# A change to a kernel

A Trainium2 kernel in Tile. Each change is traced through the code before it is run; then its result is given, and at the end why.

## The inputs

From the reference program:

~~~python
D_MODEL = 2048
BATCH = 1
SEQ = 256
DEPTH = 1
DEC_BATCH = 8
DEC_SEQ = 1
PAST_LEN = 2048
PAGE_SIZE = 128
D_MIX = D_MODEL
D_A = D_MIX // 2
D_B = D_MIX - D_A
H_A = 4
DK = D_A // H_A
DV = D_A // H_A
G_B = 8
CONV_W = 3
D_FF = 5504
CHUNK = 64
GATE_CAP = 15.0
EPS = 1e-6
D_IN_TOT = 4 * D_A + 2 * H_A + 3 * D_B
kernel_name = "hymba_mlstm_shortconv_macaron_step"
_drawn_inputs = setup_inputs
def setup_inputs(seed: int = 0) -> dict:
    key = jax.random.key(seed)
    ks = iter(jax.random.split(key, 32))
    f32 = jnp.float32
    def nrm(shape, scale):
        return jax.random.normal(next(ks), shape, f32) * scale
    def gain(shape):
        return 1.0 + nrm(shape, 0.05)
    b_in = jax.random.normal(next(ks), (DEPTH, H_A), f32) * 0.1
    b_fg = 3.0 + jax.random.normal(next(ks), (DEPTH, H_A), f32) * 0.1
    return {
        "x_prompt": nrm((BATCH, SEQ, D_MODEL), 1.0),
        "x_sample": nrm((DEC_BATCH, DEC_SEQ, D_MODEL), 1.0),
        "state_mlstm_C": nrm((DEPTH, DEC_BATCH, H_A, DK, DV), 0.1),
        "state_mlstm_n": nrm((DEPTH, DEC_BATCH, H_A, DK), 0.1),
        "state_mlstm_m": nrm((DEPTH, DEC_BATCH, H_A), 1.0),
        "state_conv": nrm((DEPTH, DEC_BATCH, CONV_W - 1, D_B), 1.0),
        "norm_ffn1": gain((DEPTH, D_MODEL)),
        "ffn1_gate": nrm((DEPTH, D_MODEL, D_FF), D_MODEL ** -0.5),
        "ffn1_up": nrm((DEPTH, D_MODEL, D_FF), D_MODEL ** -0.5),
        "ffn1_down": nrm((DEPTH, D_FF, D_MODEL), D_FF ** -0.5),
        "norm_mix": gain((DEPTH, D_MODEL)),
        "w_in": nrm((DEPTH, D_MODEL, D_IN_TOT), D_MODEL ** -0.5),
        "b_gates": jnp.concatenate([b_in, b_fg], axis=-1),
        "conv_w": nrm((DEPTH, CONV_W, D_B), CONV_W ** -0.5),
        "conv_b": nrm((DEPTH, D_B), 0.02),
        "norm_mlstm": gain((DEPTH, D_A)),
        "norm_conv": gain((DEPTH, D_B)),
        "w_out": nrm((DEPTH, D_MIX, D_MODEL), D_MIX ** -0.5),
        "norm_ffn2": gain((DEPTH, D_MODEL)),
        "ffn2_gate": nrm((DEPTH, D_MODEL, D_FF), D_MODEL ** -0.5),
        "ffn2_up": nrm((DEPTH, D_MODEL, D_FF), D_MODEL ** -0.5),
        "ffn2_down": nrm((DEPTH, D_FF, D_MODEL), D_FF ** -0.5),
        "norm_final": gain((D_MODEL,)),
    }
def setup_inputs(seed=0):
    import zlib
    import numpy as np
    out = dict(_drawn_inputs(seed))
    spreads = {}
    factors = {'conv_b': 4.82, 'norm_mlstm': 3.775, 'norm_ffn2': 3.65}
    for name, (base, spread) in spreads.items():
        noise = np.random.default_rng([zlib.crc32(name.encode()), seed]).standard_normal(out[name].shape)
        drawn = base * np.exp(spread * noise) if base else spread * noise
        out[name] = __import__('jax').numpy.asarray(drawn.astype(out[name].dtype))
    for name, factor in factors.items():
        out[name] = (out[name] * factor).astype(out[name].dtype)
    return out
~~~

## The kernel

This version passes the check below. Parts that the changes do not touch are left out, as marked.

~~~python
from contextlib import ExitStack
import concourse.bass as bass
import concourse.tile as tile
from concourse import mybir
from concourse.masks import make_identity
from concourse._compat import with_exitstack
F32 = mybir.dt.float32
F32R = mybir.dt.float32r
F16 = mybir.dt.float16
BF16 = mybir.dt.bfloat16
AF = mybir.ActivationFunctionType
ALU = mybir.AluOpType
D = 2048
KB = D // 128
SEQ = 256
NS = 8
T = SEQ + NS
DFF = 5504
NFB = DFF // 128
HALVES = (range(0, 22), range(22, NFB))
DA = 1024
NH = 4
HD = 256
EPS = 1e-6
CAP = 15.0
WK = 8
WIDE = 16
# ... lines 28 to 30 left out
SEEN = 16
SUMS = (2.0**20, 2.0**60)
SQUARES = (2.0, 2.0**29)
NSTAT = 224
SPANS = [slice(128, T), slice(0, 128)]
# ... lines 36 to 48 stand in the diff
PAIR_RATIO, TOKEN_RATIO = 2.0**6, 2.0**16
V_N1, V_MIX, V_N2, V_FIN = 0, 16, 32, 48
V_ML, V_NC, V_CB, V_CW = 64, 72, 80, 88
NV = 112
Q, K, V, O, GB, GC, XC = (8 * i for i in range(7))
# ... lines 54 to 56 left out
    return [GC + cb, XC + cb, GB + cb]
MIX_ORDER = "h0 c0 h1 c1 c2 h2 c3 c4 h3 c5 c6 c7 o0 o1 o2 o3 o4 o5 o6 o7".split()
def mix_blocks(item):
    n = int(item[1])
    return {"h": head_blocks, "c": conv_blocks, "o": lambda ob: [O + ob]}[item[0]](n)
# ... lines 62 to 76 stand in the diff
            for j in blocks:
                if sevens and j in GU_SEVEN[layer]:
                    beside((layer, "gu", j), gu[j], KB)
                elif j >= first:
                    add((layer, "g", j), gu[j, 0], KB)
                    add((layer, "u", j), gu[j, 1], KB)
            b0, b1 = blocks[0], blocks[-1] + 1
            for db in range(0, KB, 2):
                both = d[db : db + 2][:, :, b0:b1, :]
                if sevens and db // 2 in DOWN_SEVEN[layer, half]:
                    beside((layer, "dd", half, db), both, b1 - b0)
                else:
                    for i in range(2):
# ... lines 90 to 108 stand in the diff
    return plan
def hymba_step(tc: tile.TileContext, a: dict):
    nc = tc.nc
    with tc.tile_pool(name="shared", bufs=1) as pool:
        bad = pool.tile([1, 1], mybir.dt.int32, name="bad")
        ident = pool.tile([128, 128], F32, name="ident")
        beyond = pool.tile([128, SEQ], F32, name="beyond")
# ... lines 116 to 121 left out
        with tc.If(again == 0, preferred_fallthrough_block=False, label="held") as held:
            pass
        with held.Else():
            step(tc, a, shared)
@with_exitstack
def step(ctx: ExitStack, tc: tile.TileContext, a: dict, shared, bad=None):
    nc = tc.nc
    ident, beyond = shared
    PSUM = bass.MemoryType.PSUM
    half_size = bad is not None
# ... lines 132 to 138 stand in the diff
    hpool = ctx.enter_context(tc.tile_pool(name="hpool", bufs=1))
    xpool = ctx.enter_context(tc.tile_pool(name="xpool", bufs=1))
    wpool = ctx.enter_context(tc.tile_pool(name="wpool", bufs=3))
    tmp = ctx.enter_context(tc.tile_pool(name="tmp", bufs=2))
    psum = ctx.enter_context(tc.tile_pool(name="psum", bufs=4, space=PSUM))
    vecs = const.tile([128, NV], F32, name="vecs")
    h = []
    hpair, hfour = [], []
    for kb in range(0, KB, 4):
        t = hpool.tile([128, 4, T], F32, name=f"h{kb}", tag=f"h{kb}")
        hfour.append(t)
# ... lines 150 to 164 left out
    if half_size:
        for _ in range(WARM):
            idle = psum.tile([128, 512], F32, tag="ps", name="idle", bufs=8)
            nc.tensor.matmul(idle[:, :128], ones16, ones16, start=True, stop=True)
    zeros = const.tile([128, SEQ], F32, name="zeros")
    nc.vector.memset(zeros, 0.0)
    rs, eps = {}, {}
    for n, g in ((D, 1.0 / (sw * sx)), (D, 1.0), (HD, 1.0), (128, 1.0)):
        rs[n, g] = s = (g / (2.0 * n)) ** (1.0 / 3.0)
        eps[n, g] = const.tile([128, 1], F32, name=f"eps{n}_{g}")
        nc.vector.memset(eps[n, g], EPS / (s * s))
# ... lines 176 to 181 stand in the diff
        nc.gpsimd.affine_select(
            beyond, beyond, pattern=[[1, SEQ]], compare_op=ALU.is_gt, fill=0.0, base=0,
            channel_multiplier=-1,
        )
    plan = weight_plan(a, half_size)
    ready = []
    def high(dst, src, scale=1.0):
        if half_size or not isinstance(scale, float):
            nc.scalar.activation(dst, src, AF.Copy, scale=scale)
        else:
            nc.scalar.copy(dst, src)
    def low(dst, src, hi, scale=1.0):
        hi = hi if half_size else hi.bitcast(F32)
        if half_size or not isinstance(scale, float):
            nc.vector.scalar_tensor_tensor(
                dst, src, scale, hi, op0=ALU.mult, op1=ALU.subtract
            )
        else:
            nc.vector.tensor_tensor(dst, src, hi, op=ALU.subtract)
# ... lines 201 to 212 stand in the diff
            parts = wpool.tile([128, WK, 2, 128], PART, tag="w", name="w", bufs=AHEAD + 1)
            raw = raw[:, :, :m]
        if key == "four":
            n = n // several * several
            raw, parts = raw[:, :n], parts[:, :n]
            nc.sync.dma_start(raw.rearrange("p (f k) m -> p f k m", f=several), src)
            pairs = [(raw, parts[:, :, 0], parts[:, :, 1])]
        elif several > 1:
            raw, parts = raw[:, : several * n], parts[:, : several * n]
            nc.sync.dma_start(raw.rearrange("p (g k) m -> p g k m", g=several), src)
            pairs = [(raw, parts[:, :, 0], parts[:, :, 1])]
        else:
            raw, both = raw[:, :n], parts[:, :n]
            nc.sync.dma_start(raw, src)
            pairs = [(raw, both[:, :, 0, :m], both[:, :, 1, :m])]
            if half_size and key == "gates":
                pairs = [
                    (raw[:, :, 32 * g : 32 * g + 16], *(both[:, :, i, 16 * g : 16 * g + 16] for i in range(2)))
                    for g in range(2)
                ]
        lows = []
        for src, h_, l_ in pairs:
# ... lines 235 to 244 stand in the diff
                low(*x)
            ready.append(tile_)
            if tile_[0][1] in ("gu", "dd"):
                sums.append(weight_sums(parts, tile_[3]))
        held.clear()
    sums, spool, rings = [], [None], []
    def small():
        if not rings:
            raws, parts = [], []
            for g in range(2):
                t = spool[0].tile([128, 16 * TH], F32, tag=f"g{g}", name=f"raw{g}")
# ... lines 256 to 264 left out
    def weight_sums(w, n):
# ... lines 266 to 268 left out
        bc = w[:, 1 : 2 * n - 1].rearrange("p (g k) h m -> p g k h m", g=2)[:, :, 0 : 2 * m - 1 : 2]
# ... lines 270 to 276 left out
    def at(delta, fn, *args):
        agenda.setdefault(int(seq[0]) + delta, []).append((fn, args))
    def tick(step=None):
        if step is None:
            seq[0] = int(seq[0]) + 1
        else:
            seq[0] += step
        for fn, args in agenda.pop(seq[0], []):
            fn(*args)
    def bank():
        return psum.tile([128, 512], F32, tag="ps", name="ps", bufs=8)
    def three(ps, wh, wl, xk, first, last):
# ... lines 289 to 322 stand in the diff
        even, odd = (x.rearrange("p (n e) s t -> p e n s t", e=2)[:, e] for e in (0, 1))
        for n, a_, b_, op in (
            (0, odd[:, :, :, left], odd[:, :, :, right], ALU.subtract),
            (1, even[:, :, :, right], odd[:, :, :, right], ALU.subtract),
            (2, out[:, 0], even[:, :, :, right], ALU.add),
            (3, even[:, :, :, left], out[:, 2], ALU.subtract),
# ... lines 329 to 335 stand in the diff
        count, k0 = len(order), 0
        def correct(ps, w, x, first, last):
# ... lines 338 to 348 stand in the diff
            last = k0 + n == count
            for ps, hi, lo in ((one, hi0, lo0), (other, hi1, lo1)):
                for i in range(n):
                    nc.tensor.matmul(
                        ps[:, :T], hi[:, i], xs[i][:, 0], start=(k0 + i == 0), stop=False
# ... lines 354 to 360 stand in the diff
                for i in range(n // 2):
                    first = k0 + i == 0
                    end = last and i == n // 2 - 1 and f in (2, 5, 6)
                    e, o = 2 * i, 2 * i + 1
                    t = forms[k0 // 2 + i]
                    a_, b_, c_ = (hi0[:, e], lo0[:, e]), (hi0[:, o], lo0[:, o]), (hi1[:, e], lo1[:, e])
                    w = (a_, b_, c_, *((s[:, f, i, 0], s[:, f, i, 1]) for f in (1, 0, 2, 3)))[f]
                    ps, rhs, own = (
                        (one[:, left], xs[e][:, :, left], False),
                        (one[:, spare], xs[o][:, :, left], False),
                        (other[:, left], t[:, 3], False),
                        (more[:, TH : 2 * TH], t[:, 0], True),
                        (more[:, 2 * TH : 3 * TH], t[:, 1], False),
                        (more[:, left], t[:, 2], False),
                        (one[:, right], xs[e][:, :, right], False),
# ... lines 376 to 394 stand in the diff
            nc.vector.tensor_tensor(z[:, 1], other[:, :T], z[:, 1], op=ALU.subtract)
            nc.vector.tensor_reduce(
                twins[:, :, next(twin)], y[:, 1:4:2, TH - SEEN :],
                axis=mybir.AxisListType.X, op=ALU.add, apply_absolute_value=True,
            )
        return z, rest
# ... lines 401 to 410 stand in the diff
                    nc.tensor.matmul(
                        ps[32 * c : 32 * c + 32], w[:, k + c, :32],
# ... lines 413 to 458 stand in the diff
        return ps
    def products_by_span(keys, x, order, spans):
        if len(spans) == 1:
            for key in keys:
                yield key, spans[0], product(key, x, order)
            return
        held = {key: [] for key in keys}
        for _ in range(len(ready) + len(plan)):
            if not ready:
                fetch()
            tile_ = ready.pop(0)
            held[tile_[0]].append(tile_)
            fetch()
        for cols in spans:
            for key in keys:
# ... lines 474 to 480 stand in the diff
                            k == len(order) - 1,
                        )
                        k += 1
                    if n_ == 0:
                        tick(0.5)
                yield key, cols, ps
    def products4(x, ahead, squares):
        ps = [bank()[:, :T] for _ in range(4)]
        ahead(FIRST[0])
        fetch()
        for g, (k0, nk, j0, nj) in enumerate(FIRST):
            if g + 1 < len(FIRST):
                ahead(FIRST[g + 1])
# ... lines 494 to 507 stand in the diff
                        nc.tensor.matmul(
                            ps[j0 + j], w[:, nk * j + k, :], x[k0 + k][:, part, :],
                            start=(k0 + k + n == 0), stop=(k0 + k == KB - 1 and n == 2),
                        )
        return ps
    def t264(tag, bufs=2, p=128):
        return tmp.tile([p, T], F32, tag=tag, name=tag, bufs=bufs)
    def split(dst, src, scale):
        high(dst[:, 0, :], src, scale)
        low(dst[:, 1, :], src, dst[:, 0, :], scale)
# ... lines 518 to 528 left out
    def watch(ps, rows=None, scalar=False):
        if half_size:
            j, n = len(stats), ps.shape[-1]
            stats.append(j)
            for r in rows or [slice(0, 128)]:
                if scalar:
                    seen = tmp.tile([128, SEEN], F32, tag="seen", name="seen", bufs=2)
                    nc.scalar.activation(
                        seen[r], ps[r, n - SEEN : n], AF.Abs, accum_out=stat[r, j : j + 1]
                    )
                    continue
                nc.vector.tensor_reduce(
                    stat[r, j : j + 1], ps[r, n - SEEN : n], axis=mybir.AxisListType.X,
                    op=ALU.add, apply_absolute_value=True,
                )
# ... lines 544 to 551 left out
    def watch_tokens(z, j):
        sq = tmp.tile([128, 2, T], BF16, tag="yc", name="tokens", bufs=2)
        nc.scalar.activation(sq, z, AF.Square)
        def rest():
# ... lines 556 to 563 left out
    def judge_pairs(pairs):
        one, other = pairs[:, 0], pairs[:, 1]
        n = one.shape[-1]
        ok = tmp.tile([128, 3, n], F32, tag="okp", name="okp", bufs=1)
# ... lines 568 to 573 left out
        nc.vector.memset(ok[:, 2], 1.0)
        nc.vector.scalar_tensor_tensor(
            ok[:, 2, :3], squares[:, 0::2], TOKEN_RATIO, squares[:, 1::2], op0=ALU.mult,
            op1=ALU.is_ge,
        )
        nc.vector.scalar_tensor_tensor(
            ok[:, 2, 3:7], downs[:, 0], TOKEN_RATIO, downs[:, 1], op0=ALU.mult, op1=ALU.is_ge
        )
        all_ok = const.tile([128, 1], F32, name=f"verdict{len(verdicts)}")
        nc.vector.tensor_reduce(all_ok, ok, axis=mybir.AxisListType.XY, op=ALU.min)
# ... lines 584 to 590 stand in the diff
        )
        all_ok = const.tile([128, 1], F32, name=f"verdict{len(verdicts)}")
        nc.vector.tensor_reduce(all_ok, ok, axis=mybir.AxisListType.X, op=ALU.min)
        verdicts.append(all_ok)
    def rsqrt(out, ssum, n, g=1.0, later=False):
# ... lines 596 to 598 left out
        def part(tag):
            if narrow:
                return tmp.tile([128, NS], F32, tag=tag + "8", name=tag + "8", bufs=2)
# ... lines 602 to 606 left out
        def newton():
# ... lines 608 to 614 left out
            nc.vector.scalar_tensor_tensor(
                out, q[:, :w], 3.0 * n * s * s, y[:, :w], op0=ALU.add, op1=ALU.mult
# ... lines 617 to 620 left out
    def column_sums(*src):
        ps = bank()[:, : src[0].shape[-1]]
        for i, s in enumerate(src):
            nc.tensor.matmul(ps, ones, s, start=(i == 0), stop=(i == len(src) - 1))
        return ps
# ... lines 626 to 632 stand in the diff
        def cut(self, kb):
            g, i = kb // WK, kb % WK
            if i == 0:
                self.groups.append(
                    xpool.tile([128, WK, 2, T], PART, tag=f"x{g}", name=f"x{self.tag}{g}")
                )
            x = self.groups[g][:, i]
            gain = gains[:, self.col + kb : self.col + kb + 1]
            if half_size and self.col == V_N1 and kb == 0:
                nc.vector.tensor_scalar(
                    x[:, 0, :], h[0], vecs[:, self.col : self.col + 1], sx, op0=ALU.mult,
# ... lines 644 to 658 stand in the diff
            side.tensor_tensor(sq, h[kb], h[kb], op=ALU.mult)
            if new:
                self.acc = sq
            else:
                side.tensor_tensor(self.acc, self.acc, sq, op=ALU.add)
        def square_pairs(self, pool, pairs):
            for i in pairs:
                if i % 4 == 0:
                    self.four = pool.tile([128, 4, 2, T], F32, tag=f"f{i // 4}", name=f"sq{i}")
                sq = self.four[:, i % 4]
                nc.scalar.activation(sq, hpair[i], AF.Square)
# ... lines 670 to 690 left out
        def finish(self, *rest):
# ... lines 692 to 695 left out
            self.ssum = column_sums(self.acc, *rest)
            rsqrt(self.r, self.ssum, D, 1.0 / (sw * sx))
            at(2, watch_norm, self.ssum)
    def ffn(layer, norm, done, start=None, end=None):
        with ExitStack() as stack:
            apool = stack.enter_context(tc.tile_pool(name=f"act_{norm.tag}", bufs=1))
            norm.fpool = fpool = stack.enter_context(
                tc.tile_pool(name=f"forms_{norm.tag}", bufs=1)
            )
            early = {}
            sevens = GU_SEVEN[layer] if half_size else []
# ... lines 707 to 714 stand in the diff
                        [128, min(WK, len(HALVES[0]) - i), 2, T], PART, tag=f"a{g}", name=f"a{g}"
                    )
                act[j] = t = groups[g][:, i % WK]
# ... lines 718 to 724 stand in the diff
                if half_size and i in (WK - 1, 2 * WK - 1, n - 1):
                    at(2, act_form, g, groups[g][:, : min(WK, n - WK * g)])
            groups, act_forms = {}, {}
            def act_form(g, x):
                n = x.shape[1] // 2
                room = min(WK, len(HALVES[0]) - WK * g) // 2
                t = spool[0].tile([128, 4, room, 2, TH], PART, tag=f"g{g}", name=f"g{g}")[:, :, :n]
                token_sums(t, x)
                act_forms[g] = [t[:, :, i] for i in range(n)]
            def by_seven(j, i):
                z, rest = join(product_pair((layer, "gu", j), norm.x, norm.forms, range(KB)))
# ... lines 736 to 747 stand in the diff
                act = {}
                def block(i, j):
                    nonlocal first
                    pg = gate_up(j, "g")
# ... lines 752 to 757 stand in the diff
                    sg = t264("tb")
                    nc.scalar.activation(sg, zg, AF.Silu)
                    pu = gate_up(j, "u")
                    zu = t264("tc")
                    nc.vector.tensor_tensor(zu, pu, norm.r, op=ALU.mult)
# ... lines 763 to 768 stand in the diff
                    if first and start is not None:
                        ps4 = start(lambda *pairs: norm.square_pairs(fpool, pairs))
                        for n, ps in enumerate(ps4):
                            early[n // 2, "gu"[n % 2]] = ps
# ... lines 773 to 780 stand in the diff
                        continue
                    block(i, j)
                apart = 2 if half == 1 and end is not None else 0
                scale = 0.5 / (sw * sa[layer])
                def joined(half, db, z, rest):
                    rest()
                    nc.vector.scalar_tensor_tensor(
                        hpair[db // 2], z, scale, hpair[db // 2], op0=ALU.mult, op1=ALU.add
                    )
                    if half == 1:
# ... lines 791 to 794 left out
                for db in range(0, KB - apart, 2):
                    if half_size and db // 2 in DOWN_SEVEN[layer, half]:
                        forms = [x for g in range(3) for x in act_forms[g]]
                        ps = product_pair((layer, "dd", half, db), act, forms, list(blocks))
                        at(1, joined, half, db, *join(ps))
                        continue
                    for i in (db, db + 1):
                        final = half_size and i == KB - 1 and half == 1
                        if final:
                            lag[0] = False
# ... lines 805 to 811 stand in the diff
                        )
                        if half == 1:
                            done(i)
                        watch(ps, scalar=True)
                lag[0] = False
                release()
                if apart:
                    keys = [(layer, "d", half, db) for db in range(KB - apart, KB)]
                    end(keys, act, list(blocks), scale)
    n1 = Norm("1", V_N1)
    def ahead(part):
        k0, n, j0, _ = part
# ... lines 824 to 833 left out
    mix(tc, a, nm, n2, h, dict(
        const=const, tmp=tmp, psum=psum, ident=ident, ones=ones, zeros=zeros, vecs=vecs, bg=bg,
        product=product, product_beside=product_beside, products2=products2, split=split, rsqrt=rsqrt, column_sums=column_sums, t264=t264,
        bank=bank, at=at, tick=tick, queue=queue, side=side,
        beyond=beyond, half_size=half_size,
        watch=watch, high=high, low=low, PART=PART, s3=s3,
# ... lines 840 to 844 left out
    def gained(kb, cols):
        gain = vecs[:, V_FIN + kb : V_FIN + kb + 1]
# ... lines 847 to 850 left out
    def scaled(k0, n, cols, dma):
# ... lines 852 to 855 left out
    def end(keys, act, order, scale):
# ... lines 857 to 863 left out
        for key, cols, ps in products_by_span(keys, act, order, spans):
            db = key[-1]
            t = h[db][:, cols]
            nc.vector.scalar_tensor_tensor(t, ps, scale, t, op0=ALU.mult, op1=ALU.add)
            sq = t264("sq")[:, : cols.stop - cols.start]
# ... lines 869 to 879 left out
        for c in late:
            scaled(KB - 4, 4, c, nc.sync)
        newton()
    early = []
    def judge_early():
        early.append(len(stats))
        judge(stat[:, : early[0]], SUMS)
        judge(squares, SQUARES)
        judge(twins.rearrange("p g n -> p (g n)"), SUMS)
        judge_pairs(twins)
# ... lines 890 to 896 stand in the diff
            ok[:, 1], late, SUMS[1], ok[:, 0], op0=ALU.is_le, op1=ALU.mult, accum_out=count
        )
        ps = bank()[:1, :1]
        for i, v in enumerate(verdicts):
            nc.tensor.matmul(ps, v, ones[:, :1], start=(i == 0), stop=False)
        nc.tensor.matmul(ps, count, ones[:, :1], start=False, stop=True)
        return ps, 128.0 * (len(verdicts) + n) - 0.5
    if half_size:
        at(2 * NFB + 2 * KB - 4, judge_early)
# ... lines 906 to 917 left out
    for k0, n, dma in ((8, 4, nc.sync), (12, 2, nc.scalar), (14, 2, nc.sync)):
        scaled(k0, n, cols, dma)
def mix(tc, a, nm, n2, h, e):
    nc = tc.nc
    const, tmp, psum, vecs, zeros, ones = (
        e["const"], e["tmp"], e["psum"], e["vecs"], e["zeros"], e["ones"])
    ident, bg = e["ident"], e["bg"]
    product, split, rsqrt, column_sums, t264 = (
        e["product"], e["split"], e["rsqrt"], e["column_sums"], e["t264"])
    bank, at, tick, queue, side = e["bank"], e["at"], e["tick"], e["queue"], e["side"]
    watch, high, low, PART = e["watch"], e["high"], e["low"], e["PART"]
    all_k = range(KB)
    def project(b, out=None, tag="ta"):
        ps = product(("in", b), nm.x, all_k)
        z = out if out is not None else t264(tag)
        nc.vector.tensor_tensor(z, ps, nm.r, op=ALU.mult)
# ... lines 934 to 942 left out
    mp = inner.enter_context(tc.tile_pool(name="mixp", bufs=1))
# ... lines 944 to 947 left out
    if e["half_size"]:
# ... lines 949 to 956 left out
        beside = e["product_beside"]("gates", nm.x)
        parts = t264("tb")
# ... lines 959 to 974 left out
    rows = mp.tile([8, 2 * HD], F32, tag="r", name="rows")
    rows = rows[:4].rearrange("p (j t) -> p j t", j=2)
# ... lines 977 to 1042 left out
        nc.scalar.activation(em, ms, AF.Exp, scale=-1.0)
# ... lines 1044 to 1050 left out
    class Head:
        def __init__(self, hd):
# ... lines 1053 to 1089 left out
                at(5 + 1.5 * n, self.sample_update, n)
                at(6 + 1.5 * n, self.sample_terms, n)
                at(6.5 + 1.5 * n, self.sample_output, n)
            at(12.5, self.squares)
            at(13.5, self.norm)
# ... lines 1095 to 1102 stand in the diff
        def mask_log_f(self):
            self.ex = []
            for sb in range(2):
                w = SEQ - 128 * sb
                x = mp.tile([128, w], F32, tag=f"ex{sb}", name="ex", bufs=2)
                if e["half_size"]:
                    nc.gpsimd.affine_select(
                        x, self.bc[:, 0, 128 * sb :], pattern=[[1, w]], compare_op=ALU.is_gt,
# ... lines 1111 to 1188 left out
        def size(self):
            self.den = mp.tile([128, 2], F32, tag="den", name="den", bufs=2)
            for tb, po in enumerate(self.po):
                nc.scalar.activation(self.den[:, tb : tb + 1], po[:, HD : HD + 1], AF.Abs)
# ... lines 1193 to 1195 left out
        def spread(self):
            self.ss = ss = mp.tile([128, 2], F32, tag="ss", name="ss", bufs=2)
            for tb, po in enumerate(self.po):
                junk = mp.tile([128, HD], F32, tag="jkh", name="jkh")
                nc.scalar.activation(
                    junk, po[:, :HD], AF.Square, scale=self.den[:, tb : tb + 1],
                    accum_out=ss[:, tb : tb + 1],
                )
# ... lines 1204 to 1291 left out
        def sample_update(self, n):
            rb, c = self.rb[n], self.c[n]
            for b in range(2):
                col = SEQ + 2 * n + b
# ... lines 1296 to 1309 left out
        def sample_output(self, n):
            for b in range(2):
                col = SEQ + 2 * n + b
# ... lines 1313 to 1317 left out
        def squares(self):
            self.sq = mp.tile([128, 2, NS], F32, tag="sq8", name="sq8")
            nc.scalar.activation(self.sq, ha[self.hd][:, :, SEQ:T], AF.Square)
        def norm(self):
# ... lines 1322 to 1324 left out
        def scale(self):
# ... lines 1326 to 1330 left out
    class Conv:
# ... lines 1332 to 1355 left out
        def col(self, j):
# ... lines 1357 to 1376 left out
        def scale(self):
            self.newton()
            col = vecs[:, V_NC + self.cb : V_NC + self.cb + 1]
# ... lines 1380 to 1384 left out
        def low(self):
# ... lines 1386 to 1421 left out
    with tc.tile_pool(name="x3a", bufs=1, reuse_waits="tile") as x3p:
# ... lines 1423 to 1433 left out
        order = list(range(8, 16)) + list(range(8))
        for db, ps in enumerate(e["products2"]([("out", 0), ("out", 1)], x3, order)):
            result(db, ps)
        for db in range(2, KB):
# ... lines 1438 to 1465 left out
    order = list(range(8, 16)) + list(range(8))
# ... lines 1467 to 1494 left out
    got = run_bass_kernel_spmd(nc, [feed], core_ids=[0]).results[0]
# ... lines 1496 to 1511 left out
~~~

## The check

Each version is built for the chip and then run in the instruction-level simulator with its race detector on. The run must end, and the outputs must be finite and agree with the reference within bounds. A version can fail by a data race, a semaphore race, a deadlock, NaN or inf, wrong values, a read of memory that it has not written, or a refusal by the build. The simulator fills memory that was never written with NaN and refuses most reads of bytes that still belong to an earlier tile. Tile gives a tile its slot at its first write; tiles of one tag take their slots in the order in which the code first writes them, while other ready work may be reordered; a deadlock over slots is found when the kernel is built.

## Change 1, to the kernel above

~~~diff
--- before.py
+++ after.py
@@ -36,13 +36,14 @@
 BRANCHING = [getattr(mybir.EngineType, e) for e in ("SP", "Activation", "PE", "DVE")]
 FIRST = [(k, 1, 0, 4) for k in range(4)]
 FIRST += [(k, 2, j, 2) for k in range(4, KB, 2) for j in (0, 2)]
+def spread(b0, b1, n):
+    return [b0 + i for i in range(b1 - b0) if (i + 1) * n // (b1 - b0) > i * n // (b1 - b0)]
 GU_SEVEN = {
-    n: [b0 + i for b0, b1 in ((first, 21), (22, NFB - 1)) for i in range(b1 - b0) if i % 5 in (0, 2, 3)]
-    for n, first in (("1", 7), ("2", 3))
+    "1": spread(7, 21, 9) + spread(22, NFB - 1, 13), "2": spread(4, 21, 10) + spread(22, NFB - 1, 13),
 }
 DOWN_SEVEN = {
-    ("1", 0): (1, 2, 3, 5, 6, 7), ("1", 1): (1, 3, 4, 6),
-    ("2", 0): (1, 2, 3, 5, 6, 7), ("2", 1): (1, 3, 4),
+    ("1", 0): (1, 3, 4, 6, 7), ("1", 1): (1, 3, 4, 6),
+    ("2", 0): (1, 3, 4, 6, 7), ("2", 1): (1, 3, 4),
 }
 PAIRS = sum(len(v) for v in GU_SEVEN.values()) + sum(len(v) for v in DOWN_SEVEN.values())
 TH = T // 2
@@ -62,15 +63,16 @@
 def weight_plan(a, sevens):
     plan = []
     def add(key, src, n, m=128):
-        parts = -(-n // (WIDE if sevens else WK))
+        halves = sevens and key[0] in ("in", "out")
+        parts = -(-n // (WIDE if sevens and not halves else WK))
         cut = [n * i // parts for i in range(parts + 1)]
-        for k0, k1 in zip(cut, cut[1:]):
-            plan.append((key, src[:, k0:k1, :], k1 - k0, m, 1))
+        for i, (k0, k1) in enumerate(zip(cut, cut[1:])):
+            plan.append((key, src[:, k0:k1, :], k1 - k0, m, 1, i if halves else None))
     def beside(key, rows, n):
         rows = rows.rearrange("g p k m -> p g k m")
         for k0 in range(0, n, WK):
             n_ = min(WK, n - k0)
-            plan.append((key, rows[:, :, k0 : k0 + n_, :], n_, 128, 2))
+            plan.append((key, rows[:, :, k0 : k0 + n_, :], n_, 128, 2, None))
     def ffn(layer, first):
         gu, d = a[f"w{layer}gu"], a[f"w{layer}d"]
         for half, blocks in enumerate(HALVES):
@@ -90,19 +92,17 @@
                         add((layer, "d", half, db + i), both[i], b1 - b0)
     four = a["w1gu"][0:2].rearrange("j g p k m -> p (j g) k m")
     for k0, nk, j0, nj in FIRST:
-        plan.append(("four", four[:, j0 : j0 + nj, k0 : k0 + nk, :], nj * nk, 128, nj))
+        plan.append(("four", four[:, j0 : j0 + nj, k0 : k0 + nk, :], nj * nk, 128, nj, None))
     ffn("1", 2)
     add("gates", a["wg"], KB, 64)
     for item in MIX_ORDER:
         for b in mix_blocks(item):
             add(("in", b), a["win"][b], KB)
     half = KB // 2
-    if sevens:
-        beside(("two", 0), a["wout"][0:2], KB)
-    else:
-        for k0 in (0, half):
-            for db in range(2):
-                add(("out", db), a["wout"][db][:, k0 : k0 + half], half)
+    for k0 in (0, half):
+        for db in range(2):
+            src = a["wout"][db][:, k0 : k0 + half]
+            plan.append((("out", db), src, half, 128, 1, db if sevens else None))
     for db in range(2, KB):
         add(("out", db), a["wout"][db], KB)
     ffn("2", 0)
@@ -132,7 +132,7 @@
     PART = F16 if half_size else F32R
     sw, sx, s3 = (SW, SX, S3) if half_size else (1.0, 1.0, 1.0)
     sa = SA if half_size else {"1": 1.0, "2": 1.0}
-    AHEAD = 3 if half_size else 2
+    AHEAD = 6 if half_size else 2
     queue = nc.gpsimd if half_size else nc.sync
     side = nc.gpsimd if half_size else nc.vector
     const = ctx.enter_context(tc.tile_pool(name="const", bufs=1))
@@ -176,6 +176,7 @@
     gains = vecs
     if half_size:
         gains = const.tile([128, V_FIN], F32, name="gains")
+        whole = const.tile([128, V_FIN], F32, name="whole")
     if half_size:
         make_identity(nc, ident)
         nc.gpsimd.memset(beyond, 1.0)
@@ -201,12 +202,15 @@
     def fetch():
         if not plan:
             return
-        key, src, n, m, several = plan.pop(0)
+        key, src, n, m, several, sub = plan.pop(0)
         if half_size and key == "four":
             raw, parts = small()
+        elif half_size and sub == 1:
+            raw, parts = (t[:, WK:] for t in pair)
         elif half_size:
             raw = wpool.tile([128, WIDE, 128], F32, tag="wraw", name="wraw", bufs=3)
             parts = wpool.tile([128, WIDE, 2, 128], PART, tag="w", name="w", bufs=4)
+            pair[:] = raw, parts
             raw = raw[:, :, :m]
         else:
             raw = wpool.tile([128, WK, 128], F32, tag="wraw", name="wraw", bufs=AHEAD + 1)
@@ -235,10 +239,21 @@
             high(h_, src, sw)
             lows.append((l_, src, h_, sw))
         release()
-        held.append((lows, (key, parts[:, :, 0], parts[:, :, 1], n), parts))
+        held.append((lows, (key, parts[:, :, 0], parts[:, :, 1], n, size(key, sub)), parts))
         if not lag[0]:
             release()
-    held, lag = [], [False]
+    held, lag, pair = [], [False], []
+    def size(key, sub):
+        return 0 if key == "four" else 2 if half_size and sub is None else 1
+    def room():
+        if not plan:
+            return False
+        asked = sum(t[4] for t in ready) + sum(t[1][4] for t in held)
+        return asked + size(plan[0][0], plan[0][5]) <= AHEAD
+    def take(key):
+        got, hi, lo, n, _ = ready.pop(0)
+        assert got == key, (got, key)
+        return hi, lo, n
     def release():
         for lows, tile_, parts in held:
             for x in lows:
@@ -289,34 +304,44 @@
         nc.tensor.matmul(ps, wh, xk[:, 0, :], start=first, stop=False)
         nc.tensor.matmul(ps, wh, xk[:, 1, :], start=False, stop=False)
         nc.tensor.matmul(ps, wl, xk[:, 0, :], start=False, stop=last)
-    def product(key, x, order, m=128, soon=False):
+    def product_wide(key, x, order, final):
+        ps, k = bank()[:, :T], 0
+        count = len(order)
+        while k < count:
+            while room() or not ready:
+                fetch()
+            hi, lo, n = take(key)
+            if room() and not (final and k):
+                fetch()
+            if k == 0:
+                tick()
+            for i in range(n):
+                three(ps, hi[:, i], lo[:, i], x[order[k]], k == 0, k == count - 1)
+                k += 1
+                if k == (n if n < count else n // 2):
+                    release()
+                    tick(0.5)
+            release()
+        return ps
+    def product(key, x, order, m=128, final=False):
+        if half_size and key[1] in ("g", "u", "d"):
+            return product_wide(key, x, order, final)
         tick()
-        if lag[0]:
-            release()
         ps = bank()[:m, :T]
-        count, k, half = len(order), 0, 0.5
-        while k < count:
-            while plan and len(ready) + len(held) < AHEAD:
+        k, half = 0, 0.5
+        while k < len(order):
+            while room() or not ready:
                 fetch()
-            got, hi, lo, n = ready.pop(0)
-            assert got == key, (got, key)
-            one = half_size and n == count
-            if soon and k == 0:
-                fetch()
+            hi, lo, n = take(key)
             for i in range(n):
                 three(
-                    ps, hi[:, i, :m], lo[:, i, :m], x[order[k]], k == 0, k == count - 1
+                    ps, hi[:, i, :m], lo[:, i, :m], x[order[k]], k == 0, k == len(order) - 1
                 )
                 k += 1
-                if one and i == n // 2 - 1 and not soon:
-                    fetch()
-                if one and i == n // 2 - 1:
-                    tick(half)
-            if not one and not soon and (k < count or lag[0]):
+            if (k < len(order) or lag[0]) and room():
                 fetch()
-            if not one:
-                tick(half)
-                half = 0
+            tick(half)
+            half = 0
         return ps
     def token_sums(out, x):
         left, right = slice(0, TH), slice(TH, T)
@@ -329,7 +354,6 @@
         ):
             nc.vector.tensor_tensor(out[:, n], a_, b_, op=op)
     def product_pair(key, x, forms, order):
-        tick()
         one, other, more = bank(), bank(), bank()
         left, right = slice(0, TH), slice(TH, T)
         spare = slice(T, T + TH)
@@ -338,11 +362,13 @@
             nc.tensor.matmul(ps, w[0], x[:, 1], start=first, stop=False)
             nc.tensor.matmul(ps, w[1], x[:, 0], start=False, stop=last)
         while k0 < count:
-            while plan and len(ready) + len(held) < AHEAD or not ready:
+            while room() or not ready:
                 fetch()
-            got, hi, lo, n = ready.pop(0)
-            assert got == key, (got, key)
-            release()
+            hi, lo, n = take(key)
+            if room():
+                fetch()
+            if k0 in (0, WK):
+                tick()
             s = sums.pop(0)
             (hi0, lo0), (hi1, lo1) = ((hi[:, r:], lo[:, r:]) for r in (0, n))
             xs = [x[order[k0 + i]] for i in range(n)]
@@ -354,7 +380,7 @@
                     )
                 if n % 2:
                     correct(ps[:, :T], (hi[:, n - 1], lo[:, n - 1]), xs[n - 1], False, False)
-            fetch()
+            release()
             if last or k0 == 0:
                 tick(0.5)
             for f in range(7):
@@ -376,19 +402,18 @@
                     )[f]
                     correct(ps, w, rhs, first and own, end)
             k0 += n
-            if k0 == n:
-                tick()
         return one, other, more
     def join(banks):
         one, other, more = banks
-        y = tmp.tile([128, 5, TH], F32, tag="y5", name="y5", bufs=1)
+        y = spool[0].tile([128, 4, TH], F32, tag="y4", name="y4", bufs=2)
+        u = t264("ta")[:, :TH]
         p = more[:, : 3 * TH].rearrange("p (n t) -> p n t", n=3)
         z = y[:, 0:4].rearrange("p (g s) t -> p g (s t)", g=2)
         nc.scalar.copy(y[:, 0], one[:, T : T + TH])
         def rest():
-            nc.vector.tensor_tensor(y[:, 4], y[:, 0], p[:, 0], op=ALU.subtract)
+            nc.vector.tensor_tensor(u, y[:, 0], p[:, 0], op=ALU.subtract)
             nc.vector.tensor_tensor(
-                y[:, 1:3], p[:, 1:3], y[:, 4].unsqueeze(1).to_broadcast([128, 2, TH]), op=ALU.add
+                y[:, 1:3], p[:, 1:3], u.unsqueeze(1).to_broadcast([128, 2, TH]), op=ALU.add
             )
             nc.vector.tensor_tensor(y[:, 3], p[:, 1], y[:, 2], op=ALU.add)
             nc.vector.tensor_tensor(z[:, 0], one[:, :T], z[:, 0], op=ALU.add)
@@ -401,10 +426,9 @@
     def product_beside(key, x):
         tick()
         ps = bank()[:, :T]
-        while plan and len(ready) + len(held) < AHEAD:
+        while room() or not ready:
             fetch()
-        got, hi, lo, n = ready.pop(0)
-        assert got == key and n == KB, (got, key, n)
+        hi, lo, n = take(key)
         for k in range(0, n, 4):
             for term, (w, part) in enumerate(((hi, 0), (hi, 1), (lo, 0))):
                 for c in range(4):
@@ -413,46 +437,25 @@
                         x[k + c][:, part, :], start=(k + term == 0),
                         stop=(k + 4 == KB and term == 2), tile_position=(0, 32 * c),
                     )
-            if k == KB // 2 - 4:
+            if k == KB // 2 - 4 and room():
                 fetch()
         return ps
-    def products_two(x, order):
-        ps = [bank()[:, :T] for _ in range(2)]
-        for k0 in range(0, KB, WK):
-            tick()
-            while plan and len(ready) + len(held) < AHEAD:
-                fetch()
-            got, hi, lo, n = ready.pop(0)
-            assert got == ("two", 0) and n == WK, got
-            for j in range(2):
-                for i in range(n):
-                    k = k0 + i
-                    three(
-                        ps[j], hi[:, WK * j + i], lo[:, WK * j + i], x[order[k]], k == 0,
-                        k == KB - 1,
-                    )
-                if j == 0:
-                    fetch()
-                    tick(0.5)
-        return ps
     def products2(keys, x, order):
-        if half_size:
-            return products_two(x, order)
         ps = [bank()[:, :T] for _ in keys]
         k = 0
         while k < len(order):
             tick()
             for j, key in enumerate(keys):
-                while plan and len(ready) + len(held) < AHEAD:
+                while room() or not ready:
                     fetch()
-                got, hi, lo, n = ready.pop(0)
-                assert got == key, (got, key)
+                hi, lo, n = take(key)
                 for i in range(n):
                     three(
                         ps[j], hi[:, i, :], lo[:, i, :], x[order[k + i]], k + i == 0,
                         k + i == len(order) - 1,
                     )
-                fetch()
+                if room():
+                    fetch()
                 if j == 0:
                     tick(0.5)
             k += n
@@ -474,7 +477,7 @@
                 tick()
                 ps = bank()[:, : cols.stop - cols.start]
                 k = 0
-                for n_, (_, hi, lo, n) in enumerate(held[key]):
+                for n_, (_, hi, lo, n, _) in enumerate(held[key]):
                     for i in range(n):
                         three(
                             ps, hi[:, i, :], lo[:, i, :], x[order[k]][:, :, cols], k == 0,
@@ -494,14 +497,14 @@
                 fetch()
             else:
                 more = range(0, KB // 2, 2)
-                while len(ready) < AHEAD + 1:
+                while room():
                     fetch()
                     if more:
                         squares(more[0], more[0] + 1)
                         more = more[1:]
                 for i in more:
                     squares(i, i + 1)
-            _, hi, lo, _ = ready.pop(0)
+            hi, lo, _ = take("four")
             for n, (w, part) in enumerate(((hi, 0), (hi, 1), (lo, 0))):
                 for k in range(nk):
                     for j in range(nj):
@@ -584,7 +587,7 @@
         verdicts.append(all_ok)
     def judge(x, bounds):
         n = x.shape[-1]
-        ok = tmp.tile([128, 5 * TH], F32, tag="y5", name="ok", bufs=1)[:, :n]
+        ok = tmp.tile([128, 2 * SEQ], F32, tag="wide", name="ok", bufs=1)[:, :n]
         nc.vector.tensor_scalar(ok, x, bounds[0], None, op0=ALU.is_ge)
         nc.vector.scalar_tensor_tensor(
             ok, x, bounds[1], ok, op0=ALU.is_le, op1=ALU.mult
@@ -626,7 +629,7 @@
     class Norm:
         def __init__(self, tag, col):
             self.tag, self.col, self.x, self.acc = tag, col, [None] * KB, None
-            self.forms, self.groups = [], []
+            self.forms, self.groups, self.scaled = [], [], False
         def block(self, kb):
             self.cut(kb)
             self.square(kb)
@@ -644,15 +647,32 @@
                     op1=ALU.mult,
                 )
                 nc.vector.tensor_scalar_mul(gains, vecs[:, :V_FIN], sx)
+                nc.vector.tensor_scalar_mul(whole, vecs[:, :V_FIN], sx * sw * sx)
                 low(x[:, 1, :], h[0], x[:, 0, :], gain)
             else:
                 split(x, h[kb], gain)
             self.x[kb] = x
             return x
         def form(self, g):
-            t = self.fpool.tile([128, 4, 4, 2, TH], PART, tag=f"f{g}", name=f"f{g}")
+            t = xpool.tile([128, 4, 4, 2, TH], PART, tag=f"x{g}", name=f"f{g}")
             token_sums(t, self.groups[g])
             self.forms += [t[:, :, i] for i in range(4)]
+        def renew(self, *blocks):
+            for kb in blocks:
+                g, i = kb // WK, kb % WK
+                if kb == 0:
+                    self.new = []
+                if i == 0:
+                    self.new.append(
+                        self.fpool.tile([128, WK, 2, T], PART, tag=f"f{g}", name=f"r{g}")
+                    )
+                t, x = t264("sq"), self.new[g][:, i]
+                gain = whole[:, self.col + kb : self.col + kb + 1]
+                nc.vector.scalar_tensor_tensor(t, h[kb], gain, self.r, op0=ALU.mult, op1=ALU.mult)
+                split(x, t, 1.0)
+        def swap(self):
+            self.groups, self.scaled = self.new, True
+            self.x = [t[:, i] for t in self.new for i in range(WK)]
         def square(self, kb):
             new = self.acc is None
             sq = t264("acc", 1) if new else t264("sq")
@@ -707,8 +727,14 @@
             def gate_up(j, which):
                 return early.pop((j, which), None) or product((layer, which, j), norm.x, range(KB))
             first = True
-            def activated(j, i, zu, sg):
-                nc.vector.tensor_tensor(zu, zu, sg, op=ALU.mult)
+            unit = 1.0 / (sw * sx)
+            def activated(j, i, zu, sg, src=None):
+                if src is None:
+                    nc.vector.tensor_tensor(zu, zu, sg, op=ALU.mult)
+                else:
+                    nc.vector.scalar_tensor_tensor(
+                        zu, src, unit, sg, op0=ALU.mult, op1=ALU.mult
+                    )
                 g = i // WK
                 if i % WK == 0:
                     groups[g] = apool.tile(
@@ -718,7 +744,7 @@
                 high(t[:, 0, :], zu, sa[layer])
                 rest = t[:, 1, :], zu, t[:, 0, :], sa[layer]
                 if lag[0] and j < blocks[-1] - 2:
-                    at(0.5 if j in sevens and j + 1 in sevens else 1.5, low, *rest)
+                    at(1.5, low, *rest)
                 else:
                     low(*rest)
                 n = len(blocks) // 2 * 2
@@ -736,12 +762,9 @@
                 sg = t264("tb")
                 def halves():
                     rest()
-                    nc.vector.tensor_tensor(
-                        z, z, norm.r.unsqueeze(1).to_broadcast([128, 2, T]), op=ALU.mult
-                    )
-                    nc.scalar.activation(sg, z[:, 0], AF.Silu)
+                    nc.scalar.activation(sg, z[:, 0], AF.Silu, scale=unit)
                 at(1, halves)
-                at(2, activated, j, i, z[:, 1], sg)
+                at(2, activated, j, i, z[:, 1], sg, z[:, 1])
             if half_size:
                 spool[0] = stack.enter_context(tc.tile_pool(name=f"seven_{norm.tag}", bufs=1))
             for half, blocks in enumerate(HALVES):
@@ -752,6 +775,14 @@
                     if first:
                         norm.finish()
                         first = False
+                    if norm.scaled:
+                        sg = t264("tb")
+                        nc.scalar.activation(sg, pg, AF.Silu, scale=unit)
+                        watch(pg, scalar=True)
+                        pu = gate_up(j, "u")
+                        activated(j, i, t264("tc"), sg, pu)
+                        watch(pu, scalar=True)
+                        return
                     zg = t264("ta")
                     nc.vector.tensor_tensor(zg, pg, norm.r, op=ALU.mult)
                     watch(pg, scalar=True)
@@ -763,6 +794,8 @@
                     activated(j, i, zu, sg)
                     watch(pu, scalar=True)
                 for i, j in enumerate(blocks):
+                    if half_size and j == (5 if start is not None else 3):
+                        norm.swap()
                     if j in sevens:
                         by_seven(j, i)
                         continue
@@ -773,8 +806,10 @@
                         for which in "gu":
                             early[2, which] = product((layer, which, 2), norm.x, range(KB))
                     if half_size and j == (3 if start is not None else 1):
+                        for n in range(WK):
+                            at(1 + n / 2, norm.renew, 2 * n, 2 * n + 1)
                         for g in range(2):
-                            at((4 + 2 * g) if start is not None else (1 + g), norm.form, g)
+                            at(6 + g + (start is not None), norm.form, g)
                     lag[0] = half_size and j >= (3 if start is not None else 1)
                     if (j, "g") in early and not first:
                         at(j / 2 + 1, block, i, j)
@@ -805,7 +840,7 @@
                             release()
                         ps = product(
                             (layer, "d", half, i), act, list(blocks),
-                            soon=final,
+                            final=final,
                         )
                         nc.vector.scalar_tensor_tensor(
                             h[i], ps, scale, h[i], op0=ALU.mult, op1=ALU.add
@@ -890,7 +925,7 @@
     def judge_late():
         late = stat[:, early[0] : len(stats)]
         n = len(stats) - early[0]
-        ok = tmp.tile([128, 2, NSTAT], F32, tag="y5", name="ok", bufs=1)[:, :, :n]
+        ok = tmp.tile([128, 2, NSTAT], F32, tag="wide", name="ok", bufs=1)[:, :, :n]
         nc.vector.tensor_scalar(ok[:, 0], late, SUMS[0], None, op0=ALU.is_ge)
         count = const.tile([128, 1], F32, name="count")
         nc.vector.scalar_tensor_tensor(
@@ -1095,8 +1130,7 @@
             at(14.5, self.scale)
         def load_decays(self):
             if e["half_size"]:
-                bc = tmp.tile([128, 5 * TH], F32, tag="y5", name="bc", bufs=1)
-                self.bc = bc[:, : 2 * SEQ].rearrange("p (j t) -> p j t", j=2)
+                self.bc = tmp.tile([128, 2, SEQ], F32, tag="wide", name="bc", bufs=1)
             else:
                 self.bc = mp.tile([128, 2, SEQ], F32, tag="bc", name="bc", bufs=1)
             queue.dma_start(self.bc, drows[self.hd].partition_broadcast(128))
~~~

### Trace

1. The diff, hunk by hunk.
- `spread`, `GU_SEVEN`, `DOWN_SEVEN`: which blocks use the seven-product form; `PAIRS` follows.
- `weight_plan`: a sixth field `sub`; "in" and "out" become 8-block halves of one 16-block slot; `beside(("two", 0))` goes.
- `AHEAD` 6, in half slots; tile `whole` [128,48] F32.
- `fetch`, `size`, `room`, `take`, `pair`: slot sharing in `wraw` (3 bufs) and `w` (4 bufs).
- `product_wide`, `product`, `product_pair`, `product_beside`, `products2`, `products4`: fetch, release and tick positions.
- `join`: `y4` in `spool[0]`, 2 bufs; `u` in "ta". `judge`, `judge_late`, `bc`: tag "wide".
- `Norm`: `form` moves to `xpool` tag `x{g}`; `renew` writes `f{g}`; `swap`.
- `ffn`: scaled path with `unit`, new `at` times.

2. Weight slots. `room` allows 6 half units. With `ready` = A1,B0,B1,C0,C1,D0 and A0 consumed, the tiles are A to D, four in `w`. Taking A1 and fetching D1 stays in D; E0 is fetched only after A1's matmuls are emitted, so E's wait is on earlier code. Full tiles give 3 ahead plus the current one, again 4. `sub == 1` always follows `sub == 0` in the plan, because "in" gives i = 0, 1 and the out loop gives db = 0, 1; `pair` therefore holds the right tile. This closes.

3. Can `while room() or not ready: fetch()` spin for ever? That needs an empty plan, empty `ready` and a tile in `held`. In layer 1, `if final: lag[0] = False` and `release()` precede the last product. In layer 2 the two `apart` keys are still queued when the loop ends, so `ready` is not empty. Closed.

4. `renew` against `swap`. In layer 1 at j = 3, let S = int(seq). `at(1 + n / 2, ...)` gives S+1, S+1.5, ..., S+4.5. A g or u product has one tile with n = count = 16, so `product_wide` ticks at k = 0 and k = 8: j = 3 visits S+1 to S+2.5 and j = 4 visits S+3 to S+4.5. The eighth renew (blocks 14, 15) runs at S+4.5, before `norm.swap()` at j = 5. In layer 2 j = 1, 2 play the same part before j = 3. Every block of `new` is written before its first read. `self.r` is written in `finish` at the first block, and `whole` in `cut` of n1 block 0.

5. Scale: `r` carries 1/(sw·sx), `whole` carries sx·sw·sx, so the renewed x is normalised h times gain times sx; weights carry sw and `unit` removes sw·sx. Right.

6. `form` on tag `x0`: 4·4·2·132 = 4224 elements, and the x group has 8·2·264 = 4224. In layer 1 it runs at S+7 (j = 6), when the old x's last reader (j = 4) is emitted and `groups` is the new set. Layer 2 runs it at S+6 and S+7, with the swap before S+5. The first seven-block is 8 in layer 1 (9·2//14 = 1) and 5 in layer 2 (10·2//17 = 1), both later. Closed by those numbers. The `f{g}` slots held squares of 4·2·264·4 = 8448 bytes, equal to `r{g}`.

7. `join`: `y4` has two slots; a gate/up z is read by `activated` at +2 and last by its `low`, which may come 1.5 later but is still emitted before the join after next, so a second slot covers it. "wide" holds 512 floats; `judge_late` needs at most 448 and `judge(twins)` needs 2·PAIRS = 2·62 = 124. Enough. `seven_` grows by 4224 bytes; the total cannot be formed from the printed lines.

8. The clock in the down products: does `product_wide` tick twice as intended? The test is `if k == (n if n < count else n // 2)`. Half 0 has 22 blocks, cut [0, 11, 22]: the first tile ticks at k = 11, and the second runs k = 12 to 22 without meeting 11. One half tick.
Half 1 has 21 blocks, cut [0, 21·1//2 = 10, 21]: tile sizes 10 and 11. The first tile meets k == 10 and ticks 0.5. The second has n = 11, and its first trip makes k = 11 == n, so it ticks 0.5 again. A product thus visits S+1, S+1.5, S+2, and the next `tick()` goes to S+3. The old code added `half`, then `half = 0`, so the second chunk added nothing.

9. Who depends on that count? `at(2 * NFB + 2 * KB - 4, judge_early)` is 86 + 32 − 4 = 114 after the base. It stands before the layer 2 feed-forward code, whose call is in a left-out line; counting starts there.
gu half 0: 22·2 = 44. Down half 0: plain products one each, pairs two each (`k0 in (0, WK)`), total 16, so 60. gu half 1: 42, so 102.
Down half 1, with `DOWN_SEVEN["2", 1] = (1, 3, 4)`:
- db 0: 103, 103.5, 104; db 1: 105, 105.5, 106.
- pair 1: 107, 107.5, 108, 108.5.
- db 4: 109 to 110; db 5: 111 to 112.
- pair 3: 113, 113.5, then `tick()` at k0 = 8 gives 114.
`judge_early` therefore runs inside the product of pair 3. With the old clock pair 4 would take 111 and 112, its `rest` would run at 113, and 114 came after all pairs.

10. What does `judge_early` read? `judge(twins.rearrange("p g n -> p (g n)"), SUMS)` and `judge_pairs(twins)` take all PAIRS columns. The only printed writer is the `tensor_reduce` into `twins[:, :, next(twin)]` in `rest`, run by `joined` at +1 after the product. Pairs 3 and 4 of layer 2 are the last two columns, and their writes are emitted after 114. The Vector engine reads columns with no earlier write in program order, and Tile orders accesses by that order, so no schedule supplies them. The allocation of `twins` is in left-out lines; whether a memset covers it is not seen. With an in-range preset the verdict is harmless; with zeros the bound 2^20 fails and the held second pass recomputes.

11. Are other agenda entries lost at the skipped halves (104.5, 106.5)? Integer keys are all visited. `low` at 1.5 is scheduled only for j < blocks[-1] − 2 and is run by gu ticks. `done` has left-out lines, so its entries cannot be closed here.

12. Weight sums in `product_pair`: `fetch` before and `release` after the first matmuls may hold one more sum tile than before; the tag's depth is left out. A blocked sum write waits only on matmuls of the current tile, which need nothing from it, so no cycle shows.

13. Weighing: slots, renewal, scales and forms close. The extra half tick for 10 and 11 blocks is certain, and it moves `judge_early` ahead of the last two `twins` writes. The expected failure is a read of never-written bytes in `judge(twins, ...)`, unless an unseen initialisation covers them. Space in the seven pool is the smaller remaining risk.

Verdict before the run: it reads memory that it has not written, or goes out of bounds (chance of passing: 27 in 100).

### Result

The version read memory that it had not written, or went out of bounds.

~~~text
RuntimeError: Attempt to read data for sbuf tensor twins_176 (id: 27) accessed memory that's partially uninitialized
~~~

## Trying a fix

Steps 8 to 10 found it: the tile of 11 in half 1 meets `k == n` again, so `judge_early` at 114 reads `twins` before pairs 3 and 4 are written, as `twins_176` says. The mark must come from a product's first tile only.

~~~diff
--- before.py
+++ after.py
@@ -316,8 +316,9 @@
             if k == 0:
                 tick()
+                middle = n if n < count else n // 2
             for i in range(n):
                 three(ps, hi[:, i], lo[:, i], x[order[k]], k == 0, k == count - 1)
                 k += 1
-                if k == (n if n < count else n // 2):
+                if k == middle:
                     release()
                     tick(0.5)
~~~

Each wide product now takes one half tick. In layer 2's last down products, pair 3 takes 109 and 110, pair 4 takes 111 and 112, and its `rest` runs at 113, one before `judge_early`. The release at 11 goes, but the one after each tile remains. No space is added. A fault in the later verdict or output code may still have been hidden. Chance of passing: 85 in 100.

The patched version passed the check.

The run confirms that the patch cures the fault: `twins` is read without complaint and the outputs agree; no run was on a chip. Only the extra half tick goes, with the release after the first block of the tile of 11; the release after the tile stays. The forecast's count to 113 and 114 starts at the layer 2 feed-forward call, which is in left-out lines, and the pass fits it.

## Why change 1 failed

The rule comes from the code's own clock: work put at a fixed count is emitted when the count gets there, so every write it reads must be emitted before it, at an earlier count or earlier within the same one. Before the change `product` set `half = 0` after its first tile, so a second tile added nothing to the clock. On a chip the read would return stale bytes (not run): the verdict would rest on them and miss two pairs. Whether an output suffers depends on those bytes and on left-out lines.

The trace in hindsight. Steps 8 to 10 decided it. Recounted, their ticks and the order of the reads and writes hold, as do the 62 pairs and 124 columns of step 7. Step 10's remark that an in-range preset would make the verdict harmless is too strong: two pairs would then pass without being judged. Step 10 left open whether a memset covered `twins`; "partially uninitialized" settles that none covered all that was read. That the call stands just before the layer 2 feed-forward code rested on left-out lines; the message and the pass agree. Steps 7 (space), 11 (`done`) and 12 (sum slots) rested on left-out lines too; the pass of the patched version shows no failure there.

To carry over. When a change rewrites where a program-order clock ticks, recount the ticks for unequal tile sizes such as 10 and 11. Then check that work scheduled at a fixed count still comes after every write it reads.
